# A change to a kernel

A Trainium2 kernel in raw Bass. Each change is traced through the code before it is run; then its result is given, and at the end why.

## The inputs

From the reference program:

~~~python
D_MODEL = 2048
BATCH = 1
SEQ = 256
DEPTH = 1
GRID_W = 64
CTX_LEN = 256
HA = 8
DK_A = 128
DV_A = 128
WK_A = HA * DK_A
WA = HA * DV_A
CHUNK_A = 64
POOL_WINDOWS = (2, 4, 8, 16)
N_POOL = 4
POOL_GW = 256
WB = N_POOL * POOL_GW
HQ = 8
HKV = 2
GQ = HQ // HKV
HD = 128
WC = HQ * HD
WINDOW = 128
BLOCK_Q = 128
ROPE_THETA = 10000.0
N_BRANCH = 3
BRANCH_W = 1024
D_FF = 4 * D_MODEL
N_ADA = 6
LN_EPS = 1e-5
RMS_EPS = 1e-6
ALPHA = (2.0 * DEPTH) ** 0.25
BETA = (8.0 * DEPTH) ** -0.25
COL_AQ = 0
COL_AI = COL_AQ + WK_A
COL_AG = COL_AI + WA
COL_AFF = COL_AG + WA
COL_AFB = COL_AFF + WK_A
COL_B = COL_AFB + WK_A
COL_CQ = COL_B + WB
COL_CK = COL_CQ + WC
COL_CV = COL_CK + HKV * HD
COL_GATE = COL_CV + HKV * HD
N_COLS = COL_GATE + N_BRANCH * D_MODEL
kernel_name = 'hybrid_dit_hgrn2_pool_swa_trunk'
_drawn_inputs = setup_inputs
def setup_inputs(seed: int = 0) -> dict:
    key = jax.random.key(seed)
    ks = jax.random.split(key, 20)
    def nrm(k, shape, s):
        return jax.random.normal(k, shape, jnp.float32) * s
    return {
        'x': nrm(ks[0], (BATCH, SEQ, D_MODEL), 1.0),
        'c': nrm(ks[1], (BATCH, D_MODEL), 1.0),
        'ctx': nrm(ks[2], (BATCH, CTX_LEN, D_MODEL), 1.0),
        'c_ctx': nrm(ks[3], (D_MODEL,), 1.0),
        'w_ada': nrm(ks[4], (DEPTH, D_MODEL, N_ADA * D_MODEL), 0.3 * D_MODEL ** -0.5),
        'b_ada': nrm(ks[5], (DEPTH, N_ADA * D_MODEL), 0.02),
        'w_in': nrm(ks[6], (DEPTH, D_MODEL, N_COLS), D_MODEL ** -0.5),
        'hgrn_lb': nrm(ks[7], (DEPTH, 2, WK_A), 0.1),
        'hgrn_norm': 1.0 + nrm(ks[8], (DEPTH, WA), 0.1),
        'pool_w': nrm(ks[9], (DEPTH, N_POOL, POOL_GW, POOL_GW), POOL_GW ** -0.5),
        'pool_scale': 1.0 + nrm(ks[10], (DEPTH, WB), 0.1),
        'attn_sink': nrm(ks[11], (DEPTH, HQ), 0.5),
        'w_branch': nrm(ks[12], (DEPTH, N_BRANCH, BRANCH_W, D_MODEL), BRANCH_W ** -0.5),
        'w_out': nrm(ks[13], (DEPTH, D_MODEL, D_MODEL), BETA * D_MODEL ** -0.5),
        'ln1_g': 1.0 + nrm(ks[14], (DEPTH, D_MODEL), 0.1),
        'ln1_b': nrm(ks[15], (DEPTH, D_MODEL), 0.02),
        'w_ff1': nrm(ks[16], (DEPTH, D_MODEL, D_FF), D_MODEL ** -0.5),
        'w_ff2': nrm(ks[17], (DEPTH, D_FF, D_MODEL), BETA * D_FF ** -0.5),
        'ln2_g': 1.0 + nrm(ks[18], (DEPTH, D_MODEL), 0.1),
        'ln2_b': nrm(ks[19], (DEPTH, D_MODEL), 0.02),
    }
def setup_inputs(seed=0):
    import zlib
    import numpy as np
    out = dict(_drawn_inputs(seed))
    spreads = {}
    factors = {'ctx': 8.0,
     'c_ctx': 8.0,
     'b_ada': 3.76,
     'hgrn_norm': 23.758,
     'pool_scale': 8.0,
     'attn_sink': 8.0,
     'ln1_b': 2.745,
     'ln2_b': 2.931}
    for name, (base, spread) in spreads.items():
        noise = np.random.default_rng([zlib.crc32(name.encode()), seed]).standard_normal(out[name].shape)
        drawn = base * np.exp(spread * noise) if base else spread * noise
        out[name] = jnp.asarray(drawn.astype(out[name].dtype))
    for name, factor in factors.items():
        out[name] = (out[name] * factor).astype(out[name].dtype)
    return out
~~~

## The kernel

This version passes the check below. Parts that the changes do not touch are left out, as marked.

~~~python
from contextlib import ExitStack
import numpy as np
import concourse.bass as bass
from concourse import mybir
F32 = mybir.dt.float32
F32R = mybir.dt.float32r
U8 = mybir.dt.uint8
ALU = mybir.AluOpType
ACT = mybir.ActivationFunctionType
AX = mybir.AxisListType.X
P = 128
D = 2048
T = 256
C = 256
KT = D // P
PW = 512
CK = 4
HEADS = 8
HD = 128
GRID_W = 64
ALPHA = 2.0 ** 0.25
LN_EPS = 1e-5
RMS_EPS = 1e-6
SCALE = HD ** -0.5
NEG = -1e30
WINDOWS = (2, 4, 8, 16)
LEVELS = (128, 64, 32, 16, 8, 4, 2, 1, 0)
RAW = 4
EXTRA = 4
PAN_AQ, PAN_AI, PAN_AG, PAN_AF, PAN_B, PAN_CQ, PAN_CKV, PAN_GATE = 0, 2, 4, 6, 10, 12, 14, 15
V_C, V_CC, V_BADA, V_NORM, V_PSC, V_L1G, V_L1B, V_SINK, NV = (
    0, 16, 32, 128, 136, 144, 160, 176, 184)
K_ID, K_TRI, K_COS, K_SIN, K_SEL, NK = 0, 128, 384, 640, 896, 898
R_BG1, R_BG2, R_L1G, R_L1B, R_L2G, R_L2B = range(6)
SUMS = (12, 13, 14, 15, 16, 17, 18, 19, 8, 9, 10, 11, 20, 21, 22, 23)
BRANCHES = (0, 2, 1)
class Stream:
    def __init__(self):
        self.order, self.place, self.nth = [], {}, {}
        self.count = {"s": 0, "p": 0, "a": 0}
        self.split_order = []
        self.ring = RAW + EXTRA
        self.slots, self.uses, self.holder = [], [], []
    def add(self, kind, name, n, src, index):
        self.place[name, n] = at = len(self.order)
        slot = at % self.ring
        before = [m for m in range(at) if self.slots[m] == slot]
        self.slots.append(slot)
        self.uses.append(len(before) + 1)
        self.holder.append(before[-1] if before else None)
        self.nth[name, n] = self.count[kind]
        self.count[kind] += 1
        self.order.append((kind, name, n, src, index))
        if kind == "s":
            self.split_order.append((name, n))
    def slot(self, name, n):
        return self.slots[self.place[name, n]]
    def full(self, name, n):
        return 16 * self.uses[self.place[name, n]]
    def half(self, name, n, h):
        return 2 * self.nth[name, n] + h
    def following(self, name, n):
        i = self.nth[name, n] + 1
        return self.split_order[i] if i < len(self.split_order) else None
def stream():
    st = Stream()
    def panel(name, first, n, src, index):
        st.add("s", name, first + n, src, index)
    for kc in range(4):
# ... lines 70 to 73 left out
        for k in range(4):
            if kc == 3 and k == 2:
                panel("vals", 0, 3, "w_in", 4 * PAN_AI + 3)
            st.add("p", "ada", 8 * kc + 4 + k, "w_ada", 16 + 4 * kc + k)
    st.ring = RAW
    done = 0
    def summed():
        nonlocal done
        st.add("a", "sum", done, "w_ada", 4 * SUMS[done // 4] + done % 4)
        done += 1
# ... lines 84 to 115 left out
ST = stream()
class Panels:
    def __init__(self):
        self.used = self.blocks = 0
        self.emptied = {"A": 0, "V": 0}
        self.bank = {}
        self.last, self.base, self.before, self.own = {}, {}, {}, {}
    def add(self, name, first, chunks, banks, who):
        for n in range(first, first + chunks):
            for h in range(2):
                if n == first + chunks - 1 and h == 1:
                    self.base[name, first] = self.blocks
                    self.blocks += len(banks)
                    self.last[ST.half(name, n, h)] = ("blk_done", self.blocks)
                else:
                    self.used += 1
                    self.last[ST.half(name, n, h)] = ("w_used", self.used)
        self.before[name, first] = [self.bank.get(b) for b in banks]
# ... lines 134 to 137 left out
def panels():
# ... lines 139 to 146 left out
    for i in range(2):
        for n, who in enumerate("VAV"):
            pn.add("mix", 12 * i + 4 * n, 4, four, who)
    for j in range(3):
        for pp in range(4):
            pn.add("gates", 24 * j + 6 * pp, 4, (0, 1), "A")
            pn.add("gates", 24 * j + 6 * pp + 4, 2, (2, 3), "V")
    for i in range(4):
        pn.add("out", 4 * i, 4, (0, 1) if i % 2 == 0 else (2, 3), "V")
    for f in range(4):
        for i in range(4):
            pn.add("mlp", 32 * f + 4 * i, 4, four, "V")
        for i in range(4):
            pn.add("mlp", 32 * f + 16 + 4 * i, 4, (0, 1) if i % 2 == 0 else (2, 3), "V")
    return pn
PN = panels()
def build(nc, vecs, cst, rcnt, masks, xT, xtok, rows, w_ada, w_in, pool_w, w_br, w_out, w_f1, w_f2, outT):
    weights_of = {"w_ada": w_ada, "w_in": w_in, "w_br": w_br, "w_out": w_out, "w_f1": w_f1, "w_f2": w_f2}
    with ExitStack() as ctx:
        KB = 1024
        SIZE = 222 * KB + 512
        arena = ctx.enter_context(nc.sbuf_tensor("arena", [P, SIZE // 4], F32))
        base = (nc.sbuf_base - SIZE) // 32 * 32
        def at(name, shape, off, dt=F32):
            return nc.alloc_sbuf_tensor_at(name, shape, dt, offset=base + int(off))
        slots = [at(f"raw{n}", [P, CK, PW], off * KB)
                 for n, off in enumerate((0, 8, 16, 24, 160, 168, 184, 208))]
        whi = at("whi", [P, 4, 2, PW], 32 * KB, F32R)
        wlo = at("wlo", [P, 4, 2, PW], 48 * KB, F32R)
        hCL = at("hCL", [P, KT, 2, C + T], 64 * KB, F32R)
        hC, hL = hCL[:, :, :, 0:C], hCL[:, :, :, C:]
        def ctx_half(name, first, n):
            whole = at(name, [P, n, C + T], 64 * KB + first * 2 * KB)
            return whole[:, :, 0:C]
        q_t = ctx_half("q_t", 0, HEADS)
        ya = ctx_half("ya", 8, HEADS)
        cq = ctx_half("cq", 16, HEADS)
        xb = ctx_half("xb", 24, HEADS)
        pw_sb = ctx_half("pw_sb", 0, 8)
        rc_sb = ctx_half("rc_sb", 8, 4)
        gz = ctx_half("gz", 12, 4)
        g1b = ctx_half("g1b", 16, 8)
        res = at("res", [P, 2, D], 64 * KB)
        acc = at("acc", [P, 2, D], 80 * KB)
        g2b = at("g2b", [P, D], 96 * KB)
        lng = at("lng", [P, D], 112 * KB)
        lnb = at("lnb", [P, D], 120 * KB)
        xin = at("xin", [P, KT, 2, T], 128 * KB)
        lfk = at("lfk", [P, 2 * HEADS, T], 128 * KB)
        lf = at("lf", [P, 2 * HEADS, T], 144 * KB)
# ... lines 197 to 208 left out
        h4 = at("h4", [P, 2, 4, T], 184 * KB)
        am = at("am", [P, 2, PW], 192 * KB)
        ht = at("ht", [P, 2, 2, T], 196 * KB)
        mk_in = at("mk_in", [P, 7, P], 200 * KB)
# ... lines 213 to 248 left out
        main = ctx.enter_context(nc.psum_tensor("main", [P, 4, 512], F32))
        side = ctx.enter_context(nc.psum_tensor("side", [P, 4, 512], F32))
        ADA_PS = 448
        def sem(name):
            return ctx.enter_context(nc.semaphore(name))
        raw_full = [sem(f"raw_full{i}") for i in range(RAW + EXTRA)]
        x_in = [sem(f"x_in{i}") for i in range(4)]
        hi_made, lo_made, ada_used, raw_used = sem("hi_made"), sem("lo_made"), sem("ada_used"), sem("raw_used")
# ... lines 257 to 271 left out
        def head_blocks(t, g, h):
            return t[:, 4 * g:4 * g + 4].rearrange("p e (n a h) -> p (e n) a h", a=2, h=h)
        def level_blocks(t, h):
            return t.rearrange("p e (n a h) -> p (e n) a h", a=2, h=h)
        def keys_of(unit):
            return slice(384, 512) if unit % 2 == 0 else slice(256, 384)
        def heads_of(it, b):
            first = (it % 2) * PW + HD * b
            return slice(first, first + HD)
        def cols(n):
            return slice(PW * n, PW * (n + 1))
        def in_rows(t, n):
            return t[:, 2 * n:2 * n + 2]
        def as_rows(psum):
            return psum.rearrange("p (a b) -> p a b", b=C)
        def spread(n):
            return rows[n:n + 1].to_broadcast([P, D])
        block = ctx.enter_context(nc.Block())
        @block.sync
        def _(sp):
            for n, (kind, name, k, src, index) in enumerate(ST.order):
                if name == "ada" and k % 8 == 4:
                    kt = 4 * (k // 8)
                    sp.dma_start(xin[:, kt:kt + 4].rearrange("p k v t -> p (k v t)"),
                                 xT[:, kt * 2 * T:(kt + 4) * 2 * T]).then_inc(x_in[k // 8], 16)
                if ST.holder[n] is not None:
                    was, old, o, _, _ = ST.order[ST.holder[n]]
                    if was == "p":
                        sp.wait_ge(raw_used, ST.nth[old, o] + 1)
                    elif was == "s":
                        sp.wait_ge(lo_made, ST.half(old, o, 1) + 1)
                    else:
                        sp.wait_ge(ada_used, ST.nth[old, o] + 1)
                slot = ST.slots[n]
                sp.dma_start(slots[slot][:].rearrange("p a b -> p (a b)"),
                             weights_of[src][index]).then_inc(raw_full[slot], 16)
            for n in (1, 3, 5, 7):
                sp.wait_ge(y_out, n + 1)
                sp.dma_start(outT[n // 4, :, cols(n % 4)], res[:, n // 4, cols(n % 4)]).then_inc(stored, 16)
        @block.scalar
        def _(act):
            A = nc.scalar.activation
            drain = nc.scalar.drain
            def split(name, n, halves=(0, 1)):
                slot = ST.slot(name, n)
                act.wait_ge(raw_full[slot], ST.full(name, n))
                for h in halves:
                    q = ST.half(name, n, h)
                    if q >= 4:
                        which, count = PN.last[q - 4]
                        act.wait_ge(ended[which], count)
                    nc.scalar.copy(whi[:, q % 4], slots[slot][:, 2 * h:2 * h + 2]).then_inc(hi_made, 1)
            def split_after(name, n):
                if ST.following(name, n):
                    split(*ST.following(name, n))
            def blk(name, first, b):
                act.wait_ge(blk_done, PN.base[name, first] + b + 1)
            act.dma_start(vv[:], vecs).then_inc(vec_in, 16)
            act.dma_start(cs[:], cst).then_inc(cst_in, 16)
            act.wait_ge(vec_in, 16)
            A(sm[:].rearrange("p v k -> p (v k)"), vv[:, V_C:V_C + 2 * KT], ACT.Sigmoid).then_inc(silu_sig, 1)
            act.wait_ge(silu_in, 1)
            act.wait_ge(cleared, 1)
            nc.scalar.copy(sR[:, :, 0:2], sm[:].rearrange("p v k -> p k v")).then_inc(silu_hi, 1)
            def sums_out(n):
                act.wait_ge(raw_used, 4 * n + 4)
                if n >= 2:
                    act.wait_ge(am_used, n - 1)
                nc.scalar.copy(am[:, n % 2], side[:, 1 + n % 2]).then_inc(am_out, 1)
            def modulated(kc):
                for kt in range(4 * kc, 4 * kc + 4):
                    act.wait_ge(h_tmp, kt + 1)
                    nc.scalar.copy(hCL[:, kt, 0], ht[:, kt % 2].rearrange("p v t -> p (v t)")).then_inc(h_hi, 1)
            act.wait_ge(cst_in, 16)
            sums_out(0)
# ... lines 347 to 356 left out
            for n in range(3, 12):
                split_after("vals", n)
                if n % 4 == 3:
                    t = n // 4
                    for b in range(4):
                        blk("vals", 4 * t, b)
                        if t < 2:
                            dst = (vc, vl)[b // 2][:, b % 2, PW * t:PW * (t + 1)]
                        elif b < 2:
                            dst = ak[:, b]
                        else:
                            dst = av[:, 2 * (b - 2):2 * (b - 1)].rearrange("p a n -> p (a n)")
                        nc.scalar.copy(dst, main[:, b]).then_inc(freed["A"], 1)
            def key_copy(it):
                act.wait_ge(key_tr, it + 1)
                nc.scalar.copy(kcT[:], side[:, 0:2].rearrange("p a b -> p (a b)")).then_inc(key_cp, 1)
            def state_copy(it):
                act.wait_ge(st_ps, it + 1)
                nc.scalar.copy(st[:, 4 * it:4 * it + 4].rearrange("p a b -> p (a b)"), side[:, 2]).then_inc(st_cp, 1)
            def gate_log(it, b):
                L = zLs[b % 2]
                drain()
                A(L[:], z4[:, b], ACT.Abs)
                drain()
                A(L[:], L[:], ACT.Exp, scale=-1.0)
                drain()
                A(L[:], L[:], ACT.Ln, bias=1.0).then_inc(z_log, 1)
            def gate_keys(it, b):
                act.wait_ge(z_arg, it * 4 + b + 1)
                A(kctx[:, b], zLs[b % 2][:, 0:C], ACT.Exp).then_inc(key_in, 1)
            act.wait_ge(cleared, 2)
            nc.scalar.preload_act_table_set("natural_log_exp_and_others")
            for it in range(4):
# ... lines 390 to 402 left out
                for b in range(4):
                    blk("forget", 4 * it, b)
                    nc.scalar.copy(z4[:, b], main[:, b]).then_inc(freed["A"], 1)
            for k in range(8):
                split_after("query", k)
# ... lines 408 to 415 left out
                if k == 3:
                    for b in range(4):
                        blk("query", 0, b)
                        nc.scalar.copy(q_t[:, b], main[:, b, 0:T]).then_inc(freed["A"], 1)
                if k == 5:
                    key_copy(3)
                if k == 6:
                    state_copy(3)
            def inverse_rms(i):
                act.wait_ge(o_ms, i + 1)
                A(o_r[i], side[:, 0:2].rearrange("p a (c b) -> p (a c) b", b=T), ACT.Ln, scale=1.0 / HD, bias=RMS_EPS)
                drain()
                A(o_r[i], o_r[i], ACT.Exp, scale=-0.5).then_inc(o_rs, 1)
            def swap(h):
                g4 = cq[:, 4 * h:4 * h + 4]
                drain()
                nc.scalar.copy(qs[0:64], g4[64:128])
                nc.scalar.copy(qs[64:128], g4[0:64])
                nc.scalar.copy(ks[0:64, 0], ak[64:128, h, C:])
                nc.scalar.copy(ks[64:128, 0], ak[0:64, h, C:]).then_inc(at_sw, 1)
            for i in range(2):
                for k in range(12):
# ... lines 438 to 455 left out
                    if k == 7:
                        for b in range(4):
                            blk("mix", 12 * i + 4, b)
                            nc.scalar.copy(cq[:, i * 4 + b], main[:, b, 0:T]).then_inc(freed["A"], 1)
            act.wait_ge(vg_in, 2)
            swap(0)
            def gate_out(j, pp):
                first = 24 * j + 6 * pp
                for t in range(2):
                    blk("gates", first, t)
                    A(sg[:, t], main[:, t], ACT.Sigmoid).then_inc(freed["A"], 1)
            for h in range(2):
                for k in range(12):
# ... lines 469 to 478 left out
                    if 5 <= k <= 11 and k % 2 == 1:
                        e = (k - 5) // 2
                        act.wait_ge(at_o, h * 4 + e + 1)
                        nc.scalar.copy(cq[:, h * 4 + e], side[:, 3, 0:T]).then_inc(at_y, 1)
                    u = k - 3
                    if 0 <= u < 8:
# ... lines 485 to 505 left out
            for b in range(8):
                act.wait_ge(pool_ps, b // 2 * 2 + 2 if b < 6 else b + 1)
                A(xb[:, b], side[:, (b % 7) // 2, (b % 7) % 2 * T:(b % 7) % 2 * T + T], ACT.Identity,
                  scale=vv[:, V_PSC + b:V_PSC + b + 1]).then_inc(pool_y, 1)
            act.dma_start(ax[:], xtok).then_inc(ax_ld, 16)
            def merged_hi(pp):
                act.wait_ge(m_tr, pp + 1)
                src = side[:, 2 * (pp % 2):2 * (pp % 2) + 2].rearrange("p a (c b) -> p (a c) b", b=T)
                nc.scalar.copy(mR[:, 4 * pp:4 * pp + 4, 0], src).then_inc(m_hi, 1)
            for pp in range(4):
                for k in range(6):
# ... lines 517 to 525 left out
            for n in range(15):
                split_after("out", n)
                if n == 0:
                    act.wait_ge(blk_done, PN.base["gates", 70] + 2)
                    act.dma_start(lng[:], spread(R_L1G)).then_inc(ln_ld, 16)
                    act.dma_start(lnb[:], spread(R_L1B)).then_inc(ln_ld, 16)
                    merged_hi(3)
            def inverse_std(n, t):
                act.wait_ge(var_in, 2 * n + t + 1)
                A(rs[:, t:t + 1], mv[:, t, 1:2], ACT.Ln, bias=LN_EPS)
                drain()
                A(rs[:, t:t + 1], rs[:, t:t + 1], ACT.Exp, scale=-0.5).then_inc(rs_out, 1)
# ... lines 538 to 552 left out
                def affine(out, n):
                    k = 4 * q + n
                    return A(out, src[:, n], ACT.Identity, scale=mods2[:, KT + k:KT + k + 1],
                             bias=mods2[:, k:k + 1])
# ... lines 557 to 585 left out
        def _(pool):
# ... lines 587 to 589 left out
            TT = nc.gpsimd.tensor_tensor
            drain = nc.gpsimd.drain
            def two_parts(out, src, count):
                one = ones[:, 0:1].unsqueeze(2) if len(src.shape) == 3 else ones[:, 0:1]
                one = one.to_broadcast(list(src.shape))
                TT(out[0], src, one, ALU.mult)
                drain()
                TT(out[1], src, out[0].bitcast(F32), ALU.subtract).then_inc(count, 1)
            def level_args(i, k):
                h = LEVELS[k]
# ... lines 600 to 647 left out
            def group_values(h):
                nc.gpsimd.tensor_copy(avg[:], av[:, :, HD * h:HD * (h + 1)]).then_inc(at_v, 1)
# ... lines 650 to 660 left out
            def merge(j, pp):
                for t in range(2):
                    drain()
                    pool.wait_ge(freed["V"], PN.own["gates", 24 * j + 6 * pp + 4] + t + 1)
                    rows_m = m_t[:, t, cols(pp)].rearrange("p (a b) -> p a b", b=C)
                    TT(rows_m, rows_m, gz[:, 2 * t:2 * t + 2], ALU.add).then_inc(m_done, 1)
# ... lines 667 to 694 left out
            def residual_rows(t):
                pool.wait_ge(n_done[t], 4)
                pool.wait_ge(ln_ld, 32)
                TT(ax[:, t], res[:, t], lng[:], ALU.mult)
                drain()
                TT(ax[:, t], ax[:, t], lnb[:], ALU.add).then_inc(x1_done, 1)
            for f in range(4):
                for i in range(4):
                    first = 32 * f + 4 * i
                    for b in range(4):
                        drain()
                        pool.wait_ge(freed["V"], PN.own["mlp", first] + b + 1)
                        TT(sq[:, b], sq[:, b], sq[:, b], ALU.mult)
                        drain()
                        if f and i == 0 and b == 0:
                            pool.wait_ge(blk_done, PN.base["mlp", first - 4] + 2)
                        two_parts([hid[:, i * 4 + b, n] for n in range(2)], sq[:, b], hid_lo)
                if f == 0:
                    for t in range(2):
                        residual_rows(t)
        @block.vector
        def _(dve):
            TT, TS, STT = nc.vector.tensor_tensor, nc.vector.tensor_scalar, nc.vector.scalar_tensor_tensor
            drain = nc.vector.drain
            def split(name, n, halves=(0, 1)):
                slot = ST.slot(name, n)
                for h in halves:
                    q = ST.half(name, n, h)
                    dve.wait_ge(hi_made, q + 1)
                    TT(wlo[:, q % 4], slots[slot][:, 2 * h:2 * h + 2], whi[:, q % 4].bitcast(F32),
                       ALU.subtract).then_inc(lo_made, 1)
            def split_after(name, n):
                if ST.following(name, n):
                    split(*ST.following(name, n))
            def blk(name, first, b):
                dve.wait_ge(blk_done, PN.base[name, first] + b + 1)
            def ada_sum(n):
                slot, k = ST.slot("sum", n), n % 4
                dve.wait_ge(raw_full[slot], ST.full("sum", n))
                if k == 0 and n:
                    dve.wait_ge(asum_ps, n // 4)
                for j in range(CK):
                    s = sm[:, 0, k * CK + j:k * CK + j + 1]
                    if k == 0 and j == 0:
                        last = TS(asum[:], slots[slot][:, j], s, None, ALU.mult)
                    else:
                        drain()
                        last = STT(asum[:], slots[slot][:, j], s, asum[:], ALU.mult, ALU.add)
                last.then_inc(ada_used, 1)
            def gate1_out(n):
                dve.wait_ge(g1_ld, 16)
                dve.wait_ge(asum_ps, 9 + n)
                TT(in_rows(g1b, n), in_rows(g1b, n), as_rows(side[:, 2]), ALU.add).then_inc(bc_used, 1)
            def gate2_out(n):
                dve.wait_ge(g2_ld, 16)
                dve.wait_ge(asum_ps, 13 + n)
                TT(g2b[:, cols(n)], g2b[:, cols(n)], side[:, 2], ALU.add).then_inc(bc_used, 1)
# ... lines 752 to 755 left out
            def mods_out(kc):
                sh, sc = slice(4 * kc, 4 * kc + 4), slice(KT + 4 * kc, KT + 4 * kc + 4)
                dve.wait_ge(am_used, 2 * kc + 2)
                TT(mods1[:, sh], side[:, 0, 8 * kc:8 * kc + 8].rearrange("p (c v) -> p c v", v=2),
                   vv[:, V_BADA + 4 * kc:V_BADA + 4 * kc + 4].unsqueeze(2).to_broadcast([P, 4, 2]), ALU.add)
                STT(mods1[:, sc], side[:, 0, 32 + 8 * kc:40 + 8 * kc].rearrange("p (c v) -> p c v", v=2), 1.0,
                    vv[:, V_BADA + KT + 4 * kc:V_BADA + KT + 4 * kc + 4].unsqueeze(2).to_broadcast([P, 4, 2]),
                    ALU.add, ALU.add)
                drain()
            def modulate(kc):
                dve.wait_ge(x_in[kc], 16)
                def lo(k):
                    dve.wait_ge(h_hi, k + 1)
                    TT(hCL[:, k, 1], ht[:, k % 2].rearrange("p v t -> p (v t)"), hCL[:, k, 0].bitcast(F32),
                       ALU.subtract).then_inc(h_lo, 1)
# ... lines 771 to 834 left out
            def level_operands(i, k):
                t = lv[k % 2]
                dve.wait_ge(lv_exp, i * 9 + k + 1)
                if LEVELS[k]:
                    TT(t[:, 0], t[:, 0], q_t[:, 4 * i:4 * i + 4], ALU.mult).then_inc(lv_op, 1)
                else:
                    TT(t[:, 1], t[:, 0], t[:, 1], ALU.add).then_inc(lv_op, 1)
# ... lines 842 to 854 left out
            def outputs(i):
                dve.wait_ge(o_rs, i + 1)
                TT(o_r[i], o_r[i], side[:, 2:4].rearrange("p a (c b) -> p (a c) b", b=T), ALU.mult)
                drain()
                for e in range(4):
                    last = STT(ya[:, i * 4 + e], o_r[i][:, e], vv[:, i * 4 + (V_NORM + e):i * 4 + (V_NORM + e + 1)],
                               ya[:, i * 4 + e], ALU.mult, ALU.mult)
                last.then_inc(y_done, 1)
# ... lines 863 to 897 left out
            def branch_out(j, pp):
                first = 24 * j + 6 * pp + 4
                for t in range(2):
                    dve.wait_ge(freed["A"], PN.own["gates", first - 4] + t + 1)
                    blk("gates", first, t)
                    if j == 0:
# ... lines 904 to 910 left out
            for h in range(2):
                for k in range(12):
# ... lines 913 to 916 left out
                    if 0 <= u < 8:
# ... lines 918 to 927 left out
                        drain()
                        TS(c[:, 2:3], c[:, 1:2], -1.0, None, ALU.mult).then_inc(at_max, 1)
                        dve.wait_ge(at_exp, h * 8 + u + 1)
                        TT(c[:, 5:6], c[:, 3:4], c[:, 4:5], ALU.add)
                        drain()
                        nc.vector.reciprocal(c[:, 6:7], c[:, 5:6])
                        drain()
                        TS(pr[:, u % 2], pr[:, u % 2], c[:, 6:7], None, ALU.mult).then_inc(at_norm, 1)
                    if k % 6 == 5:
                        branch_out(0, 2 * h + k // 6)
# ... lines 938 to 947 left out
            def merged_lo(pp):
                dve.wait_ge(m_hi, pp + 1)
                src = side[:, 2 * (pp % 2):2 * (pp % 2) + 2].rearrange("p a (c b) -> p (a c) b", b=T)
                TT(mR[:, 4 * pp:4 * pp + 4, 1], src, mR[:, 4 * pp:4 * pp + 4, 0].bitcast(F32),
                   ALU.subtract).then_inc(m_lo, 1)
# ... lines 953 to 964 left out
            def out_rows(i, t):
                blk("out", 4 * i, t)
                out = res[:, t, cols(i)]
                TT(out.rearrange("p (a b) -> p a b", b=C), as_rows(main[:, 2 * (i % 2) + t]), in_rows(g1b, i),
                   ALU.mult).then_inc(freed["V"], 1)
                drain()
                TT(out, out, ax[:, t, cols(i)], ALU.add)
                drain()
                nc.vector.bn_stats(stat[:, t, i], out)
                if i == 3:
                    drain()
                    nc.vector.bn_aggr(mv[:, t], stat[:, t].rearrange("p a b -> p (a b)")).then_inc(var_in, 1)
# ... lines 977 to 984 left out
            def second_rows(q):
                TS(res[:, 1, cols(q)], res[:, 1, cols(q)], mv[:, 1, 0:1], rs[:, 1:2],
                   ALU.subtract, ALU.mult).then_inc(n_done[1], 1)
# ... lines 988 to 1010 left out
            def hidden_out(f, i):
                first = 32 * f + 4 * i
                for b in range(4):
                    if 16 * f + 4 * i + b >= 4:
                        dve.wait_ge(hid_lo, 16 * f + 4 * i + b - 3)
                    blk("mlp", first, b)
                    nc.vector.tensor_scalar_max(sq[:, b], main[:, b, 0:T], 0.0).then_inc(freed["V"], 1)
# ... lines 1018 to 1034 left out
            def last_rows(t):
                dve.wait_ge(rs_out, 3 + t)
                for q in range(4):
                    out = res[:, t, cols(q)]
                    drain()
                    STT(out, out, mv[:, t, 0:1], lng[:, cols(q)], ALU.subtract, ALU.mult)
                    drain()
                    STT(out, out, rs[:, t:t + 1], lnb[:, cols(q)], ALU.mult, ALU.add).then_inc(y_out, 1)
            def residual(t, i):
                drain()
                TT(acc[:, t, cols(i)], acc[:, t, cols(i)], g2b[:, cols(i)], ALU.mult)
                drain()
                STT(ax[:, t, cols(i)], ax[:, t, cols(i)], ALPHA, acc[:, t, cols(i)], ALU.mult, ALU.add)
# ... lines 1048 to 1067 left out
                        elif 32 * f + n < 127:
                            for t in range(2):
                                ff_out(f, n // 4 - 4, t)
                    if f == 3 and n == 17:
                        dve.wait_ge(x1_done, 2)
                    if f == 3 and 17 <= n < 25:
                        residual((n - 17) % 2, (n - 17) // 2)
            dve.wait_ge(ln_ld, 64)
            for t in range(2):
                ff_out(3, 3, t)
                last_rows(t)
        @block.tensor
        def _(pe):
            mm = nc.tensor.matmul
            def bank(name, first, b):
                need = PN.before[name, first][b]
                if need:
                    pe.wait_ge(freed[need[0]], need[1])
            def half_ready(name, n, h):
                q = ST.half(name, n, h)
                pe.wait_ge(lo_made, q + 1)
                return q % 4
            def three(out, w_hi, w_lo, x_hi, x_lo, start, stop):
                mm(out, w_hi, x_hi, start=start, stop=False)
                mm(out, w_hi, x_lo, start=False, stop=False)
                return mm(out, w_lo, x_hi, start=False, stop=stop)
            def features(name, first, x, lo, hi, ready=None, between=lambda k: None, middle=lambda k: None):
                for n in range(4):
                    for h in range(2):
                        if ready is not None:
                            ready(n, h)
                        par = half_ready(name, first + n, h)
                        for b in range(4):
                            if n == 0 and h == 0:
                                bank(name, first, b)
                            for j in range(2):
                                kt = 4 * n + 2 * h + j
                                w_hi, w_lo = (w[:, par, j, P * b:P * (b + 1)] for w in (whi, wlo))
                                last = three(main[:, b, 0:hi - lo], w_hi, w_lo, x[:, kt, 0, lo:hi], x[:, kt, 1, lo:hi],
                                             kt == 0, kt == 15)
                            if n == 3 and h == 1:
                                last.then_inc(blk_done, 1)
                        if n < 3 or h == 0:
                            last.then_inc(w_used, 1)
                        if h == 0:
                            middle(n)
                    between(n)
            def tokens(name, first, chunks, banks, x, ready=None, between=lambda k: None, apart=0):
                def half(n, h, t):
                    par = half_ready(name, first + n, h)
                    if n == 0 and h == 0:
                        bank(name, first, t)
                    for j in range(2):
                        kt = 4 * n + 2 * h + j
                        start, stop = kt == 0, kt == 4 * chunks - 1
                        own = slice(P * t, P * (t + 1))
                        out = main[:, banks + t]
                        mm(out, x[:, kt, 0, own], whi[:, par, j], start=start, stop=False)
                        mm(out, x[:, kt, 0, own], wlo[:, par, j], start=False, stop=False)
                        last = mm(out, x[:, kt, 1, own], whi[:, par, j], start=False, stop=stop)
                    end = n == chunks - 1 and h == 1
                    if end:
                        last.then_inc(blk_done, 1)
                    elif t == 1:
                        last.then_inc(w_used, 1)
                for n in range(chunks - apart):
                    if ready is not None:
                        ready(n)
                    for h in range(2):
                        for t in range(2):
                            half(n, h, t)
                    between(n)
                for t in range(2):
                    for n in range(chunks - apart, chunks):
                        if ready is not None and t == 0:
                            ready(n)
                        for h in range(2):
                            half(n, h, t)
            def ada_chunk(n):
                p, k = n // 4, n % 4
                slot = ST.slot("ada", n)
                pe.wait_ge(raw_full[slot], ST.full("ada", n))
                if k == 0 and p >= 2:
                    pe.wait_ge(am_out, p - 1)
                for j in range(CK):
                    group = slice(32 * j, 32 * j + 32)
                    last = mm(side[group, 1 + p % 2], sR[:, k * CK + j], slots[slot][:, j], start=k == 0, stop=k == 3,
                              tile_position=(0, 32 * j), skip_group_check=True)
                last.then_inc(raw_used, 1)
            def turn(p):
                pe.wait_ge(am_out, p + 1)
                first = 32 * (p % 2) + 8 * (p // 2)
                for b in range(4):
                    last = mm(side[:, 0, first + 2 * b:first + 2 * b + 2], am[:, p % 2, P * b:P * (b + 1)],
                              cs[:, K_SEL:K_SEL + 2], start=True, stop=True)
                last.then_inc(am_used, 1)
# ... lines 1164 to 1176 left out
            def inputs_ready(n, h):
                pe.wait_ge(h_lo, 4 * n + 2 * h + 2)
# ... lines 1179 to 1201 left out
            def ada_turn(n):
                pe.wait_ge(ada_used, n * 4 + 4)
                for b in range(4):
                    at_col = ADA_PS + 4 * n + b
                    last = mm(side[:, 3, at_col:at_col + 1], asum[:, P * b:P * (b + 1)], ones[:, 0:1],
                              start=True, stop=True)
                last.then_inc(asum_ps, 1)
            def ada_spread(n):
                pe.wait_ge(ada_used, n * 4 + 4)
                if n > 8:
                    pe.wait_ge(bc_used, n - 8)
                mm(side[:, 2], ones[:], asum[:], start=True, stop=True).then_inc(asum_ps, 1)
# ... lines 1214 to 1251 left out
            def keys_turned(it):
                pe.wait_ge(key_in, it * 4 + 4)
                for n in range(8):
                    last = nc.tensor.transpose(side[:, n // 4, P * (n % 4):P * (n % 4 + 1)],
                                               kctx[:, n // 2, P * (n % 2):P * (n % 2 + 1)], cs[:, K_ID:K_ID + P])
                last.then_inc(key_tr, 1)
            def states(it):
                pe.wait_ge(key_cp, it + 1)
                for b in range(4):
                    for tile in range(2):
                        last = mm(side[:, 2, HD * b:HD * (b + 1)], kcT[:, C * b + P * tile:C * b + P * (tile + 1)],
                                  vc[:, tile, heads_of(it, b)], start=tile == 0, stop=tile == 1)
                last.then_inc(st_ps, 1)
            for it in range(4):
                def between(k):
                    if k == 0:
                        if it:
                            ada_turn(3 + it)
                        if it >= 2:
                            states(it - 2)
                    if k == 3 and it:
                        keys_turned(it - 1)
                features("forget", 4 * it, hCL, 0, C + T, between=between,
                         middle=lambda k: ada_turn(3) if it == k == 0 else None)
            def query(k):
                if k == 0:
                    ada_turn(7)
                    states(2)
                if k == 4:
                    keys_turned(3)
                if k == 5:
                    states(3)
# ... lines 1284 to 1299 left out
            def outputs(i):
                pe.wait_ge(lv_cp, i * 9 + 9)
                pe.wait_ge(o_op, i + 1)
                pe.wait_ge(vg_in, i + 1)
                for e in range(4):
                    out = side[:, 2 + e // 2, T * (e % 2):T * (e % 2 + 1)]
                    own = slice(HD * e, HD * (e + 1))
                    mm(out, vg[:, 0, own], pT[:, 0, e], start=True, stop=False)
                    mm(out, vg[:, 1, own], pT[:, 1, e], start=False, stop=False)
                    mm(out, sg_st[:, 0, own], lv[0][:, 0, e], start=False, stop=False)
                    last = mm(out, sg_st[:, 1, own], lv[0][:, 1, e], start=False, stop=True)
                last.then_inc(o_ps, 1)
            for i in range(2):
                def beside(k):
                    if 1 <= k < 10:
                        level(i, k - 1)
                    if k == 10:
                        outputs(i)
                    if k == 11:
                        pe.wait_ge(o_sq, i + 1)
                        for n in range(2):
                            last = mm(side[:, n], ones[:], o_s[i][:, 2 * n:2 * n + 2], start=True, stop=True)
                        last.then_inc(o_ms, 1)
                for n in range(3):
                    features("mix", 12 * i + 4 * n, hCL, C, C + T, between=lambda k, n=n: beside(4 * n + k))
            def branch(j, pp, between):
                first = 24 * j + 6 * pp
                tokens("gates", first, 4, 0, hL, between=between)
                tokens("gates", first + 4, 2, 2, yR[j % 2], ready=lambda k: pe.wait_ge(y_lo, j + 1),
                       between=lambda k: between(4 + k))
            for h in range(2):
# ... lines 1331 to 1360 left out
                for p in range(2):
                    branch(0, 2 * h + p, lambda k, p=p: attend(6 * p + k))
            for pp in range(4):
                def spread_gate(k):
                    if k == 4 and pp % 2:
                        pe.wait_ge(at_y, 8)
                        ada_spread(8 + pp // 2)
# ... lines 1368 to 1370 left out
            for b in range(8):
# ... lines 1372 to 1377 left out
                last.then_inc(pool_ps, 1)
            def merged(pp):
                pe.wait_ge(m_done, 8 + 2 * pp + 2)
                if pp >= 2:
                    pe.wait_ge(m_lo, pp - 1)
                if pp % 2:
                    pe.wait_ge(bc_used, 3 + pp // 2)
                if pp == 0:
                    pe.wait_ge(pool_y, 8)
                for f in range(4):
                    for t in range(2):
                        out = side[:, 2 * (pp % 2) + f // 2, T * (f % 2) + P * t:T * (f % 2) + P * (t + 1)]
                        last = nc.tensor.transpose(out, m_t[:, t, PW * pp + P * f:PW * pp + P * (f + 1)],
                                                   cs[:, K_ID:K_ID + P])
                last.then_inc(m_tr, 1)
            for pp in range(4):
                def beside_last(k):
                    if k == 2 and pp:
                        merged(pp - 1)
                    if k == 4 and pp % 2:
                        pe.wait_ge(pool_y, 8)
                        if pp == 3:
                            pe.wait_ge(m_lo, 2)
                        ada_spread(10 + pp // 2)
                branch(2, pp, beside_last)
            for i in range(4):
                tokens("out", 4 * i, 4, 2 * (i % 2), mR, ready=lambda k: pe.wait_ge(m_lo, k + 1),
                       between=lambda k: merged(3) if i == 0 and k == 0 else None, apart=2 if i == 3 else 0)
            def normalized(q, t):
                if q >= 2 and t == 0:
                    pe.wait_ge(h2_lo, 2 * q - 2)
                pe.wait_ge(n_done[t], q + 1)
                for f in range(4):
                    out = side[:, 2 * (q % 2) + f // 2, T * (f % 2) + P * t:T * (f % 2) + P * (t + 1)]
                    last = nc.tensor.transpose(out, res[:, t, PW * q + P * f:PW * q + P * (f + 1)],
                                               cs[:, K_ID:K_ID + P])
                if t == 1:
                    last.then_inc(h2_tr, 1)
            normalized(0, 0)
            normalized(1, 0)
            normalized(0, 1)
            normalized(1, 1)
            for f in range(4):
                for i in range(4):
                    def after(k):
                        if f == 0 and i == 0 and k < 2:
                            normalized(2 + k, 0)
                            normalized(2 + k, 1)
                    features("mlp", 32 * f + 4 * i, h2, 0, T, ready=lambda k, h: pe.wait_ge(h2_lo, 2 * k + h + 1),
                             between=after)
                for i in range(4):
                    tokens("mlp", 32 * f + 16 + 4 * i, 4, 2 * (i % 2), hid,
                           ready=lambda k: pe.wait_ge(hid_lo, 16 * f + 4 * k + 4),
                           between=lambda k: ada_spread(12 + f) if i == 0 and k == 0 else None,
                           apart=2 if f == i == 3 else 0)
def constants():
    cst = np.zeros((P, NK), np.float32)
    cst[:, K_ID:K_ID + P] = np.eye(P)
    q, k = np.arange(P)[:, None], np.arange(P)[None, :]
    cst[:, K_TRI:K_TRI + P] = np.where(k <= q, 0.0, NEG)
    cst[:, K_TRI + P:K_TRI + 2 * P] = np.where(k >= q, 0.0, NEG)
    freq = (10000.0 ** (-np.arange(HD // 4, dtype=np.float32) / (HD // 4))).astype(np.float32)
    t = np.arange(T)
    ang = np.concatenate([(t // GRID_W).astype(np.float32)[:, None] * freq,
                          (t % GRID_W).astype(np.float32)[:, None] * freq], -1).T
    cst[:, K_COS:K_COS + T] = np.concatenate([np.cos(ang)] * 2)
    cst[:, K_SIN:K_SIN + T] = np.concatenate([-np.sin(ang), np.sin(ang)])
    for group in range(4):
        cst[32 * group:32 * group + 2, K_SEL:K_SEL + 2] = np.eye(2)
    rcnt = np.zeros((P, 4, T), np.float32)
    for n, w in enumerate(WINDOWS):
        rcnt[:, n] = 1.0 / (np.clip(t + w // 2, 0, T) - np.clip(t - w // 2, 0, T))
    masks = np.zeros((P, 7, P), np.float32)
    for n, size in enumerate((64, 32, 16, 8, 4, 2, 1)):
        masks[:, n] = q // size == k // size
    return cst, rcnt, masks.reshape(P, 7 * P)
def chunks(w):
    K, N = w.shape
    w = w.reshape(K // (CK * P), CK, P, N // PW, PW).transpose(3, 0, 2, 1, 4)
    return np.ascontiguousarray(w).reshape(-1, P, CK * PW)
def columns(v):
    return v.reshape(-1, P).T
def kernel(**inputs):
    import concourse.bacc as bacc
# ... lines 1462 to 1484 left out
    args = [nc.dram_tensor(k, v.shape, mybir.dt.from_np(v.dtype), kind="ExternalInput").ap()
            for k, v in arrays.items()]
    args.append(nc.dram_tensor("out_0", (2, P, D), F32, kind="ExternalOutput").ap())
# ... lines 1488 to 1492 left out
~~~

## The check

Each version is built for the chip and then run in the instruction-level simulator with its race detector on. The run must end, and the outputs must be finite and agree with the reference within bounds. A version can fail by a data race, a semaphore race, a deadlock, NaN or inf, wrong values, a read of memory that it has not written, or a refusal by the build. The simulator fills memory that was never written with NaN and refuses most reads of bytes that still belong to an earlier tile.

## Change 1, to the kernel above

~~~diff
--- before.py
+++ after.py
@@ -25,8 +25,9 @@
 NEG = -1e30
 WINDOWS = (2, 4, 8, 16)
 LEVELS = (128, 64, 32, 16, 8, 4, 2, 1, 0)
-RAW = 4
-EXTRA = 4
+RAW = 5
+HALVES = 3
+EXTRA = 3
 PAN_AQ, PAN_AI, PAN_AG, PAN_AF, PAN_B, PAN_CQ, PAN_CKV, PAN_GATE = 0, 2, 4, 6, 10, 12, 14, 15
 V_C, V_CC, V_BADA, V_NORM, V_PSC, V_L1G, V_L1B, V_SINK, NV = (
     0, 16, 32, 128, 136, 144, 160, 176, 184)
@@ -170,9 +171,9 @@
         def at(name, shape, off, dt=F32):
             return nc.alloc_sbuf_tensor_at(name, shape, dt, offset=base + int(off))
         slots = [at(f"raw{n}", [P, CK, PW], off * KB)
-                 for n, off in enumerate((0, 8, 16, 24, 160, 168, 184, 208))]
-        whi = at("whi", [P, 4, 2, PW], 32 * KB, F32R)
-        wlo = at("wlo", [P, 4, 2, PW], 48 * KB, F32R)
+                 for n, off in enumerate((0, 8, 16, 24, 32, 160, 168, 184))]
+        whi = at("whi", [P, HALVES, 2, PW], 40 * KB, F32R)
+        wlo = at("wlo", [P, HALVES, 2, PW], 52 * KB, F32R)
         hCL = at("hCL", [P, KT, 2, C + T], 64 * KB, F32R)
         hC, hL = hCL[:, :, :, 0:C], hCL[:, :, :, C:]
         def ctx_half(name, first, n):
@@ -317,10 +318,10 @@
                 act.wait_ge(raw_full[slot], ST.full(name, n))
                 for h in halves:
                     q = ST.half(name, n, h)
-                    if q >= 4:
-                        which, count = PN.last[q - 4]
+                    if q >= HALVES:
+                        which, count = PN.last[q - HALVES]
                         act.wait_ge(ended[which], count)
-                    nc.scalar.copy(whi[:, q % 4], slots[slot][:, 2 * h:2 * h + 2]).then_inc(hi_made, 1)
+                    nc.scalar.copy(whi[:, q % HALVES], slots[slot][:, 2 * h:2 * h + 2]).then_inc(hi_made, 1)
             def split_after(name, n):
                 if ST.following(name, n):
                     split(*ST.following(name, n))
@@ -721,7 +722,7 @@
                 for h in halves:
                     q = ST.half(name, n, h)
                     dve.wait_ge(hi_made, q + 1)
-                    TT(wlo[:, q % 4], slots[slot][:, 2 * h:2 * h + 2], whi[:, q % 4].bitcast(F32),
+                    TT(wlo[:, q % HALVES], slots[slot][:, 2 * h:2 * h + 2], whi[:, q % HALVES].bitcast(F32),
                        ALU.subtract).then_inc(lo_made, 1)
             def split_after(name, n):
                 if ST.following(name, n):
@@ -1086,7 +1087,7 @@
             def half_ready(name, n, h):
                 q = ST.half(name, n, h)
                 pe.wait_ge(lo_made, q + 1)
-                return q % 4
+                return q % HALVES
             def three(out, w_hi, w_lo, x_hi, x_lo, start, stop):
                 mm(out, w_hi, x_hi, start=start, stop=False)
                 mm(out, w_hi, x_lo, start=False, stop=False)
~~~

### Trace

1. The hunks, in order.
   - Constants: `RAW` goes 4 to 5, `EXTRA` 4 to 3, and `HALVES = 3` is new. They touch `Stream.ring`, `st.ring = RAW`, and the number of `raw_full` semaphores.
   - SBUF: `slots` move to 0, 8, 16, 24, 32, 160, 168, 184 KiB. `whi` is at 40 KiB and `wlo` at 52 KiB, with `HALVES` buffers each.
   - ACT `split`: the release wait uses `PN.last[q - HALVES]`, and the `whi` index is `q % HALVES`.
   - DVE `split`: the `wlo` and `whi` indices become `q % HALVES`.
   - PE `half_ready`: it returns `q % HALVES`.

2. Sizes. One raw slot is 4*512*4 = 8192 bytes per partition, so slot 4 fills 32 to 40 KiB. One half buffer is 2*512*4 = 4096 bytes, so three make 12 KiB: `whi` covers 40 to 52 and `wlo` 52 to 64. `hCL` starts at 64 KiB. The printed ranges meet without overlap, and the arena does not grow. `slots` has eight entries and `raw_full` has `RAW + EXTRA` = 8, so every index is in range.

3. Ring change. The first phase uses ring 8 as before; after `st.ring = RAW` the slot is `at % 5`. Could the switch reuse a slot without waiting? `before = [m for m in range(at) if self.slots[m] == slot]` searches actual slots, so `holder` is the true previous user whatever the ring. SP waits for that holder through `raw_used`, `lo_made` or `ada_used`, and `full` is 16 times the use count of that slot. The per-slot counts therefore stay right across the switch. Ring 5 otherwise allows one more load in flight than ring 4. Part of `stream` is left out, so the exact item at the switch cannot be named.

4. Aliases of the extra slots. The set 160, 168, 184 is a subset of the old one, but which item sits where has changed: old index 6 was at 184, new index 6 is at 168. Does a later tile at 168 or 184 still follow its last reader? Several tile declarations are left out. `h4` at 184 is printed, but its first writer is not. This stays undecided and carries no finding.

5. Index agreement among the three engines. ACT writes `whi[:, q % HALVES]`. DVE reads it after `hi_made >= q + 1` and writes `wlo[:, q % HALVES]`. PE waits for `lo_made >= q + 1` and reads the index that `half_ready` returns. All three use modulus 3, so each q finds its own bytes. DVE carries no release wait of its own, but `hi_made` for q follows ACT's wait for half q-3, so the old `wlo` contents have also been consumed. No stale modulus 4 is printed at these sites.

6. Release in an ordinary panel. In `features`, half (n, h) increments `w_used` as soon as its four blocks are issued. The last half of a panel is released by its final `blk_done`, which is what `Panels.add` records. Middle trip: half q=7 waits for the last use of half 4, and PE needs only one half at a time. Three buffers suffice there, with less prefetch.

7. The early `vals` splits. With four buffers, q = 0..3 needed no wait; now q=3 waits for PE to use half 0. If ACT splits q=3 before work that PE needs to reach `vals`, that would stop both engines. The ACT lines after `sums_out(0)` are left out, so this place is not decided.

8. `tokens` without `apart`. Each half runs t=0 and then t=1 back to back, and `elif t == 1: last.then_inc(w_used, 1)` releases it at once. One resident half is enough, so this closes.

9. `tokens` with `apart=2`. The call for "out" has `apart=2 if i == 3 else 0`, so i=3 runs with first=12 and chunks=4. The first loop, `for n in range(chunks - apart)`, covers n=0 and 1, that is panels 12 and 13. Then `for t in range(2): for n in range(chunks - apart, chunks): for h in range(2)` issues:
   - t=0: (14,0), (14,1), (15,0), (15,1)
   - t=1: (14,0), (14,1), (15,0), (15,1)

   Call the half number of (14,0) Q. PE needs Q, Q+1, Q+2 and Q+3 in the t=0 pass, and again in the t=1 pass. How many buffers must be live together? Four, because nothing releases a half in the t=0 pass: the `w_used` increment requires t == 1.

10. The wait chain with three buffers. PE at t=0, (15,1) executes `pe.wait_ge(lo_made, q + 1)` with q = Q+3.
    - DVE can make that increment only after `hi_made >= Q+4`.
    - ACT can make that only after `which, count = PN.last[q - HALVES]`, that is `PN.last[Q]`.
    - Half (14,0) is not the last half of its group, so `add` stored `("w_used", U)`, where U is the count after one increment for every earlier non-final half. This assumes that `ended` maps the name to that semaphore, as its printed use indicates.
    - Before its wait PE has incremented `w_used` for all halves through (13,1), giving U-1. The increment to U belongs to t=1, (14,0), which comes after the blocked t=0, (15,1) in PE's stream.

    So PE waits for DVE, DVE for ACT, and ACT for a later PE instruction.

11. Does anything else break that cycle? ACT's loop `for n in range(15): split_after("out", n)` reaches panel 15 through the generic `split`, with both halves by default. No other printed increment of `w_used` exists outside `features` and `tokens`, and each of those is matched to a count in `add`. `tokens` is printed whole. The Trainium skill's page on debugging hangs names an unsatisfiable set of semaphore waits as a usual cause of a kernel hang, and this is one. With four buffers, Q+3 waited for Q-1 = (13,1), which was already released, so the old constant exactly fitted this loop.

12. The remaining apart call. `apart=2 if f == i == 3` in the MLP has the same four-half need and would stop the same way, but it comes later. The parts of `panels` left out could set `own` or `bank`, but the counts for these halves come from the printed body of `add`.

13. Weighing. Layout, ring bookkeeping and indices agree where printed. The alias of the moved extra slots and the early `vals` splits rest on unseen lines; the latter would also be a deadlock. The cycle at "out" panels 14 and 15 does not depend on the schedule: three buffers cannot hold the four halves that `apart=2` keeps alive. The forecast is that the run stops there with PE, DVE and ACT waiting on each other, if nothing stops it earlier.

Verdict before the run: it deadlocks (chance of passing: 3 in 100).

### Result

The version deadlocked.

~~~text
DeadlockException: Deadlock detected!
simulate(): machine quiescent with 45 timeline(s) still parked — deadlock:
  core 0 I-13020: parked on SemWait { wait: SyncWait { sync_type: semaphore, id: 113, ant_name: Some("lo_made"), wait_mode: sem_ge_imm, wait_value: Some(296), wait_reg: None }, receive_overhead_ns: 29 }
  core 0 I-1303
~~~

## Trying a fix

Steps 9 to 11 found this fault. The cut message's one complete line waits for `lo_made` at 296, hence q = 295, the half (15,1) of "out" and the Q+3 of step 10. `HALVES = 3` set it off. The line for I-1303 is cut off. Step 12's MLP call needs the same mend.

~~~diff
--- before.py
+++ after.py
@@ -1404,5 +1404,5 @@
             for i in range(4):
                 tokens("out", 4 * i, 4, 2 * (i % 2), mR, ready=lambda k: pe.wait_ge(m_lo, k + 1),
-                       between=lambda k: merged(3) if i == 0 and k == 0 else None, apart=2 if i == 3 else 0)
+                       between=lambda k: merged(3) if i == 0 and k == 0 else None, apart=1 if i == 3 else 0)
             def normalized(q, t):
                 if q >= 2 and t == 0:
@@ -1431,5 +1431,5 @@
                            ready=lambda k: pe.wait_ge(hid_lo, 16 * f + 4 * k + 4),
                            between=lambda k: ada_spread(12 + f) if i == 0 and k == 0 else None,
-                           apart=2 if f == i == 3 else 0)
+                           apart=1 if f == i == 3 else 0)
 def constants():
     cst = np.zeros((P, NK), np.float32)
~~~

With `apart=1` only panel 15's two halves stay live through both passes. Half 295 waits for 292, which the first loop now releases. The counts in `add` still follow PE's order, and each bank keeps its order of sums. The risk is a left-out MLP split: half 299 now waits for PE's use of 296, which needs `h2_lo`, so a split placed early could deadlock. The moved raw slots could still race with a left-out tile. A pass is more likely than not. Chance of passing: 76 in 100.

The patched version passed the check.

The run confirms that the build and simulator check pass with five raw slots and three half buffers; the patched version was not run on a chip. The patch cures the fault. It gives up part of an overlap: after the `blk_done` of t = 0, two halves of t = 1 remain for PE instead of four. The MLP hunk was not tested alone, so its need is argued from the code, not proven by a run. No other printed call passes `apart`.

## Why change 1 failed

The rule comes from the code: every half that a pass reads before the first release must have a buffer of its own. With `apart` set to a, the t = 0 pass holds 2a halves, so three buffers allow `apart=1` and not `apart=2`. Before the change, `HALVES` was in effect 4, exactly 2a. A chip would hang too: the wait is unsatisfiable whatever the timing.

The trace in hindsight. The forecast was right for the right cause. Steps 9 and 10 decided it.

Step 6 is false in its words "as soon as its four blocks are issued": `last.then_inc(w_used, 1)` is attached to the matmul, and the Trainium skill's page on PSUM says that engine-attached updates fire on completion. The release order is unaffected. Step 10 words U wrongly: `self.used += 1` comes before the record, so U counts (14,0) itself as well as the earlier non-final halves, as the step's own U-1 requires.

Steps 4 and 7 were left open on omitted lines. The patched version keeps the moved slots and the three buffers and passes, so in the simulator neither the aliases nor the early `vals` splits fail. The same pass answers the worry, raised with the patch, about an early MLP split. Step 12's fault stands in the failing version, which stopped before reaching it; that it alone would hang was not run.

To carry over. When a rotating buffer shrinks, find the loop that revisits its entries before releasing any, and count how many entries one pass needs at once.
